# A change to a kernel

A Trainium2 kernel in raw Bass. Each change is traced through the code before it is run; then its result is given, and at the end why.

## The inputs

From the reference program:

~~~python
D_MODEL = 1024
BATCH = 1
SEQ = 256
DEPTH = 2
CHUNK = 64
N_META = 16
Q_BLOCK = 128
EPS = 1e-5
N_A_LAYERS = DEPTH // 2
N_B_LAYERS = DEPTH - N_A_LAYERS
DIFF_HEAD_DIM = 64
DIFF_HEADS = D_MODEL // (2 * DIFF_HEAD_DIM)
DIFF_V_DIM = 2 * DIFF_HEAD_DIM
ROPE_THETA = 500000.0
ROT_DIM = DIFF_HEAD_DIM // 4
MLA_HEADS = D_MODEL // 64
MLA_NOPE = 64
MLA_ROPE = 32
MLA_V = 64
Q_LORA = 3 * D_MODEL // 8
KV_LORA = D_MODEL // 4
MLA_ROPE_THETA = 10000.0
D_FF = 128 * ((8 * D_MODEL // 3 + 127) // 128)
CONV_W = 3
HEAD_DIM = 64
N_HEADS_A = D_MODEL // (2 * HEAD_DIM)
N_HEADS_B = D_MODEL // (2 * HEAD_DIM)
N_KV_B = N_HEADS_B // 4
N_HEADS_C = D_MODEL // HEAD_DIM
WINDOW_B = 128
DILATION_PAIRS = ((128, 1), (512, 4), (2048, 16))
BLOCK = 128
D_FF_2 = 4 * D_MODEL
EPS_2 = 1e-6
EVEN_IN_WIDTH = 3 * N_HEADS_A * HEAD_DIM + N_HEADS_B * HEAD_DIM + 2 * N_KV_B * HEAD_DIM
EVEN_MIX_WIDTH = (N_HEADS_A + N_HEADS_B) * HEAD_DIM
ODD_MIX_WIDTH = N_HEADS_C * HEAD_DIM
def setup_inputs(seed=0):
    out = dict(first_inputs(seed))
    for name, value in second_inputs(seed + 1).items():
        if name != "x":
            out[name + "_2"] = value
    return out
def setup_inputs(seed=0):
    import zlib
    import numpy as np
    out = dict(_drawn_inputs(seed))
    spreads = {}
    factors = {'a_sub_norm': 2.834,
     'kv_norm': 8.0,
     'kv_a_norm': 8.0,
     'b_attn_norm': 8.0,
     'b_q_a_norm': 8.0,
     'ffn_norm': 2.823,
     'ffn_conv_b': 8.0,
     'g_mix_2': 4.286,
     'a_q_gain_2': 8.0,
     'a_k_gain_2': 8.0,
     'b_q_gain_2': 8.0,
     'b_k_gain_2': 8.0,
     'c_q_gain_2': 8.0,
     'c_k_gain_2': 8.0,
     'b_sinks_2': 24.304}
    for name, (base, spread) in spreads.items():
        noise = np.random.default_rng([zlib.crc32(name.encode()), seed]).standard_normal(out[name].shape)
        drawn = base * np.exp(spread * noise) if base else spread * noise
        out[name] = __import__('jax').numpy.asarray(drawn.astype(out[name].dtype))
    for name, factor in factors.items():
        out[name] = (out[name] * factor).astype(out[name].dtype)
    return out
~~~

## The kernel

This version passes the check below. Parts that the changes do not touch are left out, as marked.

~~~python
from contextlib import ExitStack
import numpy as np
import concourse.bass as bass
from concourse import mybir
F32 = mybir.dt.float32
F32R = mybir.dt.float32r
ALU = mybir.AluOpType
ACT = mybir.ActivationFunctionType
AX = mybir.AxisListType
ds = bass.ds
P = 128
D = 1024
META = 16
SEQ = 256
T = META + SEQ
KC = D // P
NF1 = (8 * D // 3 + 127) // 128
FF1 = NF1 * P
FF2 = 4 * D
RAW = 4
SPL = 2
SLOT = 2048
BANK = 512
EPS1, EPS2 = 1e-5, 1e-6
HEAD = 6
LAM_INIT = 0.8 - 0.6
NEG = -1e30
BIG = 3e38
LAG = {"A": 2, "B": 1, "E": 1, "O": 1}
def columns(*parts):
    at, where = 0, {}
    for name, n in parts:
        where[name] = at
        at += n
    return where, at
VEC, NVEC = columns(("a_attn", 8), ("kv", 8), ("b_attn", 8), ("ffn0", 8), ("ffn1", 8), ("final", 8),
# ... lines 37 to 39 left out
CST, NCST = columns(("ident", P), ("upper", P), ("heads", P), ("cosA", T), ("sinA", T), ("cosQ", T),
                    ("sinQ", T), ("cosK", T), ("sinK", T), ("mask1", 416), ("mask2", 384))
LINEARS = (
# ... lines 43 to 71 left out
    before = None
    for name, n, spg, blocks, kcs, mw, row, first, tokens, kind, by in LINEARS:
        st = Part()
        st.name, st.slots, st.spg, st.blocks, st.kcs, st.mw = name, n, spg, blocks, kcs, mw
        st.first, st.n, st.kind, st.by = first, tokens, kind, by
        st.slot0, st.turn, st.before = len(sizes), turn, before
# ... lines 78 to 92 left out
def ge(eng, sem, i, a, c):
    if isinstance(i, int):
        if i * a + c > 0:
            eng.wait_ge(sem, i * a + c)
    else:
        assert c > 0, c
        eng.wait_ge(sem, i * a + c)
def program(nc, tokens, weights, vecs, consts, even_bias, onehot, out):
    ST, SIZES = stages()
    NSLOTS = len(SIZES)
    with ExitStack() as ctx:
        def sem(name):
            return ctx.enter_context(nc.semaphore(name))
        def sb(name, cols, dt=F32):
            return ctx.enter_context(nc.sbuf_tensor(name, [P, cols], dt))
        def overlay(prefix, *tensors):
            with ExitStack() as inner:
                return {n: inner.enter_context(nc.sbuf_tensor(prefix + n, [P, c], dt))
                        for n, c, dt in tensors}
# ... lines 112 to 132 left out
        ROPE = (("tmp", 2 * T, F32), ("shuf", 2 * T, F32), ("rot", 2 * T, F32))
        SOFT = (("S", 3 * 416, F32), ("PT", 2 * 384, F32))
        MET = (("PTm", 2 * 256, F32), ("mS", 3 * 256, F32), ("mst", 64, F32))
# ... lines 136 to 155 left out
        ps = ctx.enter_context(nc.psum_tensor("ps", [P, 8 * BANK], F32))
        def bank(b, lo=0, n=BANK, parts=slice(0, P)):
            return ps[parts, b * BANK + lo:b * BANK + lo + n]
        def c_(name, lo=0, n=None, parts=slice(0, P)):
            at = CST[name] + lo
            return cst[parts, at:at + n]
        def v_(name, k=0, parts=slice(0, P)):
            return vec[parts, VEC[name] + k:VEC[name] + k + 1]
# ... lines 164 to 169 left out
        scored = sem("scored")
# ... lines 171 to 173 left out
        o_turned = sem("o_turned")
# ... lines 175 to 182 left out
        x_rounded = sem("x_rounded")
# ... lines 184 to 199 left out
        x_rest = sem("x_rest")
        maxed = sem("maxed")
# ... lines 202 to 217 left out
        def take(s, n):
            at = count.get(s.name, 0)
            count[s.name] = at + n
            return at
        def norm(gain, e, dim, src, chunks, first, n, dst=None, extra_ssq=True):
            p = Part()
            p.gain, p.eps, p.dim, p.src, p.chunks = gain, e, dim, src, chunks
            p.first, p.n, p.dst, p.rstd = first, n, dst, None
            if extra_ssq:
                p.ssq, p.squared, p.summed = take(ssq, chunks), take(squared, chunks - 1), take(summed, 1)
                p.lned, p.rstd = take(lned, 1), take(rstd_made, 1)
            p.scaled = take(scaled, chunks)
            if dst != "h":
                p.rounded, p.rest = take(x_rounded, chunks), take(x_rest, chunks)
            return p
        def split_x(chunks):
            p = Part()
            p.rounded, p.rest, p.turned = take(x_rounded, chunks), take(x_rest, chunks), take(o_turned, chunks)
            return p
        def hcol(c, first, n):
            return h[:, c * T + first:c * T + first + n]
        def xpair(c, n):
            return x_hi[:, c * T:c * T + n], x_lo[:, c * T:c * T + n]
        def attention(o, name, heads, maps, dv, scale, meta, vunits, vwidth):
            a = Part()
            a.o, a.name, a.heads, a.maps, a.dv = o, name, heads, maps, dv
# ... lines 244 to 264 left out
        N = {}
# ... lines 266 to 306 left out
        GROUP_END = (11, 16)
        E_D, E_A = take(dve_meta, 8), take(act_meta, 16)
        FG_D, FG_A, FG_P = take(dve_meta, 5), take(act_meta, 2), take(pe_meta, 2)
# ... lines 310 to 314 left out
        def qkn_units(st, j, lag):
            first = ST["e_qk" if st.name[0] == "e" else "f_qk"]
            m = st.slot0 + j - first.slot0 - lag
            q = (atE if st.name[0] == "e" else atO).qkn
            return q, range(max(0, 2 * m), max(0, min(q.n, 2 * m + 2)))
        def from_x(ready):
            return (lambda k, n: xpair(k, n)), x_rest, ready
        def from_cols(hi_t, lo_t, stride, s, ready, chunk0=0):
            return (lambda k, n: (hi_t[:, (chunk0 + k) * stride:(chunk0 + k) * stride + n],
                                  lo_t[:, (chunk0 + k) * stride:(chunk0 + k) * stride + n])), s, ready
# ... lines 325 to 344 left out
        def blk(name, i, per_body, k, n):
            t, w, parts = dest[name]
            k += 2 if name == "dq" else 0
            return t[0:parts, ds(i * (per_body * w) + k * w, n)]
        SHUF = {"a_qk": [(p + 8) % 16 if p < 16 else p for p in range(32)],
                "dkr": [(p + 16) % 32 for p in range(32)], "uq": [(p + 16) % 32 for p in range(32)]}
        TAB = {"a_qk": "A", "dkr": "K", "uq": "Q"}
        def rope_buf(st, what, k, parts):
            t = (oA if st.name == "a_qk" else oB)[what]
            return t[0:parts, (k % 2) * T:(k % 2) * T + T]
        def norm_src(n, c):
            if n.src == "h":
                return hcol(c, n.first, n.n)
            c += 2 if n.src == "cq" else 0
            return oB2["c"][:, c * T:c * T + T]
        def norm_dst(n, c):
            if n.dst is None:
                return xpair(c, n.n)
            hi, lo = (oB2["xb_hi"], oB2["xb_lo"]) if n.dst == "xb" else (oB2["c_hi"], oB2["c_lo"])
            c += 2 if n.dst == "cq" else 0
            return hi[:, c * T:c * T + T], lo[:, c * T:c * T + T]
        def qk_of(a, u, m, lo, n):
            if a.name == "A":
                p = slice(64 * m, 64 * m + 64)
                return a.o["qk"][p, u * T + lo:u * T + lo + n], a.o["qk"][p, (8 + u) * T + lo:(8 + u) * T + lo + n]
            if a.name == "B":
                return a.o["q"][0:96, u * T + lo:u * T + lo + n], a.o["k"][0:96, u * T + lo:u * T + lo + n]
            lo -= META
            if a.name == "O":
                p, qb, kb = slice(64 * (u % 2), 64 * (u % 2) + 64), u // 2, 8 + u // 2
            elif u < 8:
                p, qb, kb = slice(64 * (u % 2), 64 * (u % 2) + 64), u // 2, 4 + u // 2
            else:
                g = (u - 8) // 4
                p, qb, kb = slice(64 * g, 64 * g + 64), 8 + (u - 8) % 4, 12
            return (a.o["qk"][p, qb * SEQ + lo:qb * SEQ + lo + n], a.o["qk"][p, kb * SEQ + lo:kb * SEQ + lo + n])
        def v_col(a, u):
            if a.name == "E" and u >= 8:
                return 512 + 64 * ((u - 8) // 4)
            return u * a.dv
        def v_unit(a, u):
            return v_col(a, u) // P
        def stat_col(a, u, m, t):
            return (u * a.maps + m) * 2 + t
        def s_cols(a, u, m, t):
            q0, nk, col = a.tiles[t]
            base = (m * a.bufs + u % a.bufs) * 416
            return base + col, nk
        def vT_of(a, unit, lo, n):
            if a.name == "B":
                return [(slice(64, P), a.o["vT"][64:P, (2 * unit + e) * T + lo:(2 * unit + e) * T + lo + n], e * 64, 64)
                        for e in range(2)]
            st = T if a.meta else SEQ
            lo -= 0 if a.meta else META
            return [(slice(0, P), a.o["vT"][:, unit * st + lo:unit * st + lo + n], 0, P)]
        def v_by(a, u):
            return min(a.vunits, u // a.per + 1)
        def turned_at(a, u):
            if a.maps == 2:
                return range(KC) if u is None else []
            if a.meta:
                return [6, 7] if u is None else [b for b, v in enumerate((10, 11, 12, 13, 16, 17)) if u == v]
            if u is None:
                return [KC - 1]
            return [(u - 4) // 2] if u >= 4 and u % 2 == 0 and u < 4 + 2 * (KC - 1) else []
        block = ctx.enter_context(nc.Block())
        @block.sync
        def _(sp):
# ... lines 413 to 415 left out
            def load(st, i, j):
                s = st.slot0 + j
                n = SIZES[s]
                ge(sp, lo_made, i, 8, 2 * (s - RAW + 1))
                at = (s % RAW) * SLOT
                row = weights[i * 4 + s:i * 4 + s + 1, :, 0:n] if isinstance(i, int) else \
                    weights[ds(i * 4 + s, 1), :, 0:n]
                sp.dma_start(raw[:, at:at + n], row.rearrange("a p n -> (a p) n")).then_inc(landed[s % RAW], 16)
# ... lines 424 to 436 left out
        def _(pe):
            def passes(target, s, w_cols, xs, start, stop, parts=P):
                at = (s % SPL) * SLOT
                hi = w_hi[:, at + w_cols.start:at + w_cols.stop]
                lo = w_lo[:, at + w_cols.start:at + w_cols.stop]
                pe.matmul(target, hi, xs[0], start=start, stop=False)
                pe.matmul(target, hi, xs[1], start=False, stop=False)
                return pe.matmul(target, lo, xs[0], start=False, stop=stop)
            def slot(st, i, j, first):
                operand, x_sem, x_at = src[st.name]
                s = st.slot0 + j
# ... lines 448 to 457 left out
                for c, b in order:
# ... lines 459 to 480 left out
                    if c == st.kcs - 1:
                        mm.then_inc(done, 1)
            def linear(st):
                if st.before:
# ... lines 485 to 501 left out
            def head_sums(q, units):
                for u in units:
                    pe.wait_ge(n_sq, q.at + u + 1)
                    if u >= 2:
                        pe.wait_ge(n_ln, q.at + u - 1)
                    pe.matmul(bank(5 + u % 2, 0, SEQ), c_("heads", 0, P), q.o["nsq"][:, (u % 2) * SEQ:(u % 2 + 1) * SEQ],
                              start=True, stop=True).then_inc(head_sq, 1)
            def norm_sum(n):
                pe.wait_ge(ssq, n.ssq + n.chunks)
                pe.matmul(bank(4, 0, n.n), ones[:, :], acc[:, 0:n.n], start=True, stop=True).then_inc(summed, 1)
            def forget_gate(st):
                pe.wait_ge(lo_made, 2 * (st.slot0 + 1))
                at = (st.slot0 % SPL) * SLOT
                for c in range(KC):
                    pe.wait_ge(x_rest, N["mix1"].rest + c + 1)
                for t in range(2):
                    for c in range(KC):
# ... lines 519 to 523 left out
                        mm = pe.matmul(to, hi_x, lo_w, start=False, stop=c == KC - 1)
                mm.then_inc(done, 1)
            def forget_sums():
                lf = oO["lf"]
                pe.wait_ge(dve_meta, FG_D + 3)
                pe.matmul(bank(4, 0, 16), c_("upper", 0, P), lf[:, 0:16], start=True, stop=True)
                pe.matmul(bank(4, 16, 16), ones[:, :], lf[:, 0:16], start=True, stop=False)
                pe.matmul(bank(4, 16, 16), c_("upper", 0, P), lf[:, 16:32], start=False, stop=True).then_inc(pe_meta, 1)
                to = slice(0, 16)
                pe.matmul(bank(7, 0, P, to), lf[:, 0:16], c_("upper", 0, P), start=True, stop=True)
                pe.matmul(bank(7, P, P, to), lf[:, 0:16], ones[:, :], start=True, stop=False)
                pe.matmul(bank(7, P, P, to), lf[:, 16:32], c_("upper", 0, P), start=False, stop=True).then_inc(pe_meta, 1)
            def turn_v(a, unit):
                if unit >= 1:
                    pe.wait_ge(v_out, a.v_out + unit)
                if a.meta and unit == v_by(a, a.meta_at[0]):
                    pe.wait_ge(dve_meta, a.md + 2)
                if a.meta and unit == v_by(a, a.meta_at[1]):
                    pe.wait_ge(act_meta, a.ma + 2)
                if a.meta and unit == v_by(a, a.meta_at[2]):
                    pe.wait_ge(act_meta, a.ma + 3)
                widths = [(META + t * P, P, t * P) for t in range(2)] + ([(0, META, 2 * P)] if a.meta else [])
                for lo, n, col in widths:
                    for parts, view, shift, w in vT_of(a, unit, lo, n):
                        tr = pe.transpose(bank(7, col + shift, w, slice(0, n)), view,
                                          cst[parts, CST["ident"] + parts.start:CST["ident"] + parts.stop])
                tr.then_inc(v_turned, 1)
            def scores(a, u):
                for m in range(a.maps):
                    if u >= 2:
                        pe.wait_ge(maxed, a.maxed + 2 * (a.maps * (u - 2) + m + 1))
                    for t, (q0, nk, col) in enumerate(a.tiles):
                        q, _ = qk_of(a, u, m, q0, P)
                        _, k = qk_of(a, u, m, a.off, nk)
                        to = bank(m * 2 + u % 2, col, nk)
                        gate = a.name == "O"
                        mm = pe.matmul(to, q, k, start=True, stop=not gate)
                        if gate:
                            mm = pe.matmul(to, oO["onehot"][0:16, u * P:u * P + P], oO["cT"][0:16, 0:nk],
                                           start=False, stop=True)
                    mm.then_inc(scored, 1)
            def turn_p(a, u):
                if a.maps == 2:
                    pe.wait_ge(combined, a.combined + u + 1)
                else:
                    pe.wait_ge(exped, a.exped + 2 * (u + 1))
                if u >= 1:
                    pe.wait_ge(pt_out, a.pt_out + u)
                    if a.meta:
                        pe.wait_ge(ptm_out, a.ptm_out + u)
                for t in range(2):
                    col, nk = s_cols(a, u, 0, t)
                    lo = 0
                    if a.meta:
                        pe.transpose(bank(5, t * P, P, slice(0, META)), a.o["S"][:, col:col + META], c_("ident", 0, P))
                        lo = META
                    tr = pe.transpose(bank(4, t * P, P), a.o["S"][:, col + lo:col + lo + P], c_("ident", 0, P))
                    if t == 1:
                        tr = pe.transpose(bank(4, 2 * P, P), a.o["S"][:, col + lo + P:col + lo + 2 * P], c_("ident", 0, P))
                tr.then_inc(turned, 1)
            def mix(a, u):
                pe.wait_ge(pt_out, a.pt_out + u + 1)
# ... lines 586 to 591 left out
                for t in range(2):
# ... lines 593 to 598 left out
                    for x, (l, r) in enumerate(parts):
                        mm = pe.matmul(bank(6, t * a.dv, a.dv), l, r, start=x == 0, stop=x == len(parts) - 1)
                mm.then_inc(mixed, 1)
            def meta_queries(a, u):
                if u in a.meta_at:
                    pe.wait_ge(v_out, a.v_out + v_by(a, u))
                if u == a.meta_at[0]:
                    for m in range(a.maps):
                        for v in range(a.heads):
                            q, k = qk_of(a, v, m, 0, META)
                            mm = pe.matmul(bank(7, (m * a.heads + v) * META, META, slice(0, META)), q, k, start=True, stop=True)
                        if m < a.maps - 1:
                            mm.then_inc(row_turn, 1)
                            pe.wait_ge(row_turn, 1)
                    mm.then_inc(pe_meta, 1)
                if u == a.meta_at[1]:
                    pe.wait_ge(dve_meta, a.md + 4 + a.maps)
                    for v in range(a.heads):
                        tr = pe.transpose(bank(7, v * META, META, slice(0, META)), a.o["mS"][0:META, v * META:(v + 1) * META],
                                          cst[0:META, CST["ident"]:CST["ident"] + META])
                    tr.then_inc(pe_meta, 1)
                if u in a.meta_at[2:]:
                    e, n = a.meta_at[2:].index(u), a.heads // 2
                    if e == 1:
                        pe.wait_ge(act_meta, a.ma + 3)
                    for v in range(e * n, (e + 1) * n):
                        mm = pe.matmul(bank(7, v % n * a.dv, a.dv, slice(0, META)), a.o["mS"][0:META, 256 + v * META:256 + (v + 1) * META],
                                       a.o["Vm"][0:META, v * a.dv:(v + 1) * a.dv], start=True, stop=True)
                    mm.then_inc(pe_meta, 1)
            def turn_o(a, x, b):
                if b >= 2:
                    pe.wait_ge(x_rest, x.rest + b - 1)
                elif a.maps == 2:
                    pe.wait_ge(maxed, a.maxed + 2 * a.maps * a.heads)
                if a.maps == 2:
                    pe.wait_ge(dve_meta, a.md + GROUP_END[b // 4])
                else:
                    pe.wait_ge(o_out, a.o_out + 2 * (b + 1))
                    if a.meta:
                        pe.wait_ge(act_meta, a.ma + 3 + b // 4)
                base = 0
                if a.meta:
                    base = META
                    pe.transpose(bank(2 + b % 2, 0, META), a.o["Om"][0:META, b * P:b * P + P],
                                 cst[0:META, CST["ident"]:CST["ident"] + META])
                for t in range(2):
                    tr = pe.transpose(bank(2 + b % 2, base + t * P, P), a.o["O"][:, t * D + b * P:t * D + b * P + P],
                                      c_("ident", 0, P))
                tr.then_inc(o_turned, 1)
            def attend(a, x):
                for u in range(a.heads + a.lag + 1):
                    if u < a.heads:
                        if u % a.per == 0 and u // a.per < a.vunits:
                            turn_v(a, u // a.per)
                        scores(a, u)
                    if a.lag <= u < a.heads + a.lag:
                        turn_p(a, u - a.lag)
                    if u > a.lag:
                        mix(a, u - a.lag - 1)
                    if a.meta:
                        meta_queries(a, u)
                    for b in turned_at(a, u + 1 - a.lag):
                        turn_o(a, x, b)
                for b in turned_at(a, None):
                    turn_o(a, x, b)
# ... lines 664 to 719 left out
        def _(act):
            def split(s0, i, half, st=None, turns=0):
                n = SIZES[s0] if not isinstance(i, int) else SIZES[s0 + 4 * i]
                if half == 0:
                    ge(act, landed[s0 % RAW], i, 16, 16 * (s0 // RAW + 1))
                    if st is not None:
                        ge(act, done, i, st.per_body, st.turn + turns)
                a, b = (0, n // 2) if half == 0 else (n // 2, n)
                to, fr = (s0 % SPL) * SLOT, (s0 % RAW) * SLOT
                act.activation(w_hi[:, to + a:to + b], raw[:, fr + a:fr + b], ACT.Copy).then_inc(hi_made, 1)
            def blocks_of(st, i, j):
                if st.spg == 2:
                    return [j // 2] if j % 2 else []
                return list(range(j * st.per, j * st.per + st.width[j] // st.mw))
            def slot(st, i, j):
# ... lines 735 to 738 left out
                else:
                    for k in ks:
                        if st.kind in ("rope", "copy"):
# ... lines 742 to 746 left out
                            else:
                                to = blk(st.name, i, pb, k, st.n)
                            act.activation(to, bank(b, 0, st.n, slice(0, st.mw)), ACT.Copy).then_inc(freedA, 1)
                        if st.kind == "kv":
                            ge(act, done, i, pb, st.turn + k + 1)
                            act.activation(oB["k"][0:64, k * T:k * T + T], bank(k % 4, 0, T, slice(0, 64)),
                                           ACT.Copy).then_inc(freedA, 1)
                        if st.kind == "relu2":
                            ge(act, done, i, pb, st.turn + k + 1)
# ... lines 756 to 768 left out
                if st.kind == "relu2":
                    for k in ks:
                        ge(act, gated, i, pb, st.gated + k + 1)
                        act.activation(oG["g_hi"][:, ds(i * (pb * SEQ) + k * SEQ, SEQ)], oG["gate"][:, (k % 2) * SEQ:(k % 2 + 1) * SEQ],
                                       ACT.Copy).then_inc(g_rounded, 1)
            def gated_a(st, i, j):
                ge(act, done, i, 8, st.turn + 2 * j + 1)
                ge(act, conved, i, 12, st.conved + 3 * (j - 1))
                lo = 2 if st.layer == 0 else 0
                at = (j % 2) * (T + 2) + lo
                act.activation(oF["abuf"][:, at:at + st.n], bank(2 * j % 4, 0, st.n), ACT.Copy).then_inc(freedA, 1)
            def gated_silu(st, i, j):
                n = T if st.layer == 0 else SEQ
                ge(act, conved, i, 12, st.conved + 3 * (j + 1))
                ge(act, gated, i, 4, st.gated + j - 1)
                at = (j % 2) * T
                act.activation(oF["silu"][:, at:at + n], oF["conv"][:, at:at + n], ACT.Silu).then_inc(silued, 1)
            def gated_hi(st, i, j):
                n = T if st.layer == 0 else SEQ
                ge(act, gated, i, 4, st.gated + j + 1)
                act.activation(oF["g_hi"][:, ds(i * (4 * T) + j * T, n)], oF["gate"][:, (j % 2) * T:(j % 2) * T + n],
                               ACT.Copy).then_inc(g_rounded, 1)
            def linear(st):
                if st.loops:
                    with act.Fori(0, st.loops) as i:
                        for j in range(4):
                            slot(st, i, j)
                for j in range(4 * st.loops, st.slots):
                    slot(st, 0, j)
                    if st.name in ("e_qk", "e_v", "f_qk", "f_v"):
                        head_squares(*qkn_units(st, j, 0))
                        head_rstd(*qkn_units(st, j, 1))
            def head_squares(q, units):
                for u in units:
                    b = (u % 2) * SEQ
                    act.wait_ge(freedD, q.ready + u + 1)
                    if u >= 2:
                        act.wait_ge(head_sq, q.at + u - 1)
                    act.activation(q.o["nsq"][:, b:b + SEQ], q.o["qk"][:, u * SEQ:u * SEQ + SEQ], ACT.Square).then_inc(n_sq, 1)
            def head_rstd(q, units):
# ... lines 809 to 815 left out
                for u in units:
                    b = (u % 2) * SEQ
                    act.wait_ge(n_ln, q.at + u + 1)
                    if u >= 2:
                        act.wait_ge(qk_done, q.at + u - 1)
                    act.activation(q.o["nrs"][:, b:b + SEQ], q.o["nln"][:, b:b + SEQ], ACT.Exp, scale=-0.5).then_inc(n_rs, 1)
            def norm_rstd(n):
                act.wait_ge(summed, n.summed + 1)
                act.activation(ln_v[:, 0:n.n], bank(4, 0, n.n), ACT.Ln, scale=1.0 / n.dim,
                               bias=eps[:, n.eps:n.eps + 1]).then_inc(lned, 1)
                act.wait_ge(lned, n.lned + 1)
                act.activation(rstd[:, 0:n.n], ln_v[:, 0:n.n], ACT.Exp, scale=-0.5).then_inc(rstd_made, 1)
            def norm_hi(n):
                for c in range(n.chunks):
                    act.wait_ge(scaled, n.scaled + c + 1)
                    act.activation(norm_dst(n, c)[0], xn[:, (c % 2) * T:(c % 2) * T + n.n], ACT.Copy).then_inc(x_rounded, 1)
            def probs(a, u):
                for m in range(a.maps):
                    for t in range(2):
                        col, nk = s_cols(a, u, m, t)
                        k = stat_col(a, u, m, t)
                        act.wait_ge(maxed, a.maxed + k + 1)
                        view = a.o["S"][:, col:col + nk]
                        act.activation(view, view, ACT.Exp, scale=-1.0, bias=nmax[:, k:k + 1],
# ... lines 840 to 845 left out
            def v_store(a, unit):
                act.wait_ge(v_turned, a.v_turned + unit + 1)
                to = a.o["V"][:, 0:2 * a.vwidth].rearrange("p (t c) -> p t c", t=2)[:, :, unit * P:unit * P + P]
                cp = act.activation(to, bank(7, 0, 2 * P).rearrange("p (t c) -> p t c", t=2), ACT.Copy)
                if a.meta:
                    cp = act.activation(a.o["Vm"][0:META, unit * P:unit * P + P], bank(7, 2 * P, P, slice(0, META)), ACT.Copy)
                cp.then_inc(v_out, 1)
            def o_store(a, u):
                act.wait_ge(mixed, a.mixed + u + 1)
                act.wait_ge(rdened, a.rdened + u + 1)
                for t in range(2):
                    k = stat_col(a, u, 0, t)
                    to = t * D + u * a.dv
                    cp = act.activation(a.o["O"][:, to:to + a.dv], bank(6, t * a.dv, a.dv), ACT.Copy,
                                        scale=rden[:, k:k + 1])
                cp.then_inc(o_out, 1)
            def x_round(a, x, b):
                n = T if a.meta else SEQ
                act.wait_ge(o_turned, x.turned + b + 1)
                gain = lam[:, 6:7] if a.maps == 2 else 1.0
                act.activation(xpair(b, n)[0], bank(2 + b % 2, 0, n), ACT.Copy, scale=gain).then_inc(x_rounded, 1)
            def meta_queries(a, u):
                if u == 2:
                    act.wait_ge(dve_meta, a.md + 2)
                    act.activation(a.o["mS"][0:META, 0:256], a.o["mS"][0:META, 0:256], ACT.Exp, scale=a.scale).then_inc(act_meta, 1)
                if u == a.meta_at[1]:
                    act.wait_ge(pe_meta, a.mp + 2)
                    act.activation(a.o["mS"][0:META, 256:256 + a.heads * META], bank(7, 0, a.heads * META, slice(0, META)),
                                   ACT.Copy).then_inc(act_meta, 1)
                if u in a.meta_at[2:]:
                    e = a.meta_at[2:].index(u)
                    act.wait_ge(pe_meta, a.mp + 3 + e)
                    act.activation(a.o["Om"][0:META, e * 512:e * 512 + 512], bank(7, 0, 512, slice(0, META)), ACT.Copy)\
                       .then_inc(act_meta, 1)
            def o_norms(a, g):
                act.wait_ge(o_sq, 8 * (g + 1))
                act.wait_ge(dve_meta, a.md + 8 + 5 * g)
                st = oA["ost"][:, 12 * g:12 * g + 12]
                act.activation(st, st, ACT.Ln, scale=1.0 / 128, bias=eps[:, 0:1]).then_inc(act_meta, 1)
                act.wait_ge(act_meta, a.ma + 5 + 2 * g)
                act.activation(st, st, ACT.Exp, scale=-0.5).then_inc(act_meta, 1)
            def attend(a, x):
                for u in range(a.heads + a.lag + 1):
                    if u < a.heads:
                        if u % a.per == 0 and u // a.per < a.vunits:
                            v_store(a, u // a.per)
                        probs(a, u)
                    if u > a.lag:
                        o_store(a, u - a.lag - 1)
                    if a.meta:
                        meta_queries(a, u)
                    for b in turned_at(a, u + 1 - a.lag):
                        x_round(a, x, b)
                if a.maps == 2:
                    for g in range(2):
                        o_norms(a, g)
                for b in turned_at(a, None):
                    x_round(a, x, b)
            def lambdas():
                act.wait_ge(dve_meta, 2)
                act.activation(lam[:, 2:4], lam[:, 0:2], ACT.Exp).then_inc(act_meta, 1)
            act.preload_act_table_set("natural_log_exp_and_others")
            act.nop().then_inc(silued, HEAD)
            for s in range(SPL):
                for half in range(2):
                    split(s, 0, half)
            act.wait_ge(consts_in, 48)
            act.wait_ge(set_up, 2)
            lambdas()
            norm_rstd(N["a_attn"])
# ... lines 916 to 960 left out
            act.wait_ge(dve_meta, FG_D + 1)
            act.activation(oO["ez"][:, :], oO["az"][:, :], ACT.Exp, scale=-1.0).then_inc(act_meta, 1)
            act.wait_ge(dve_meta, FG_D + 2)
            act.activation(oO["az"][:, :], oO["ez"][:, :], ACT.Ln).then_inc(act_meta, 1)
# ... lines 965 to 973 left out
        def _(dve):
            def split(s0, i, half):
                n = SIZES[s0] if not isinstance(i, int) else SIZES[s0 + 4 * i]
                ge(dve, hi_made, i, 8, 2 * s0 + half + 1)
                a, b = (0, n // 2) if half == 0 else (n // 2, n)
                to, fr = (s0 % SPL) * SLOT, (s0 % RAW) * SLOT
                dve.tensor_tensor(w_lo[:, to + a:to + b], raw[:, fr + a:fr + b],
                                  w_hi[:, to + a:to + b].bitcast(F32), ALU.subtract).then_inc(lo_made, 1)
            def slot(st, i, j):
                pb = 2 if st.spg == 2 else 4 * st.per
# ... lines 984 to 1018 left out
            def rotate(st, i, pb, k):
                tmp, shuf, rot = (rope_buf(st, n, k, st.mw) for n in ("tmp", "shuf", "rot"))
                ge(dve, freedA, i, pb, st.freed["A"] + k + 1)
                dve.stream_shuffle(shuf, tmp, SHUF[st.name]).then_inc(shuffled, 1)
                ge(dve, shuffled, i, pb, st.rope + k + 1)
                dve.tensor_tensor(shuf, shuf, c_("sin" + TAB[st.name], 0, T, slice(0, st.mw)), ALU.mult).then_inc(sined, 1)
                ge(dve, sined, i, pb, st.rope + k + 1)
                ge(dve, cosed, i, pb, st.rope + k + 1)
                to = kr[0:32, :] if st.name == "dkr" else blk(st.name, i, pb, k, T)
                dve.tensor_tensor(to, shuf, rot, ALU.add).then_inc(roped, 1)
            def convolve(st, i, j):
                n = T if st.layer == 0 else SEQ
                ab, cv = (j % 2) * (T + 2), (j % 2) * T
                to = oF["conv"][:, cv:cv + n]
                def tap(q):
                    at = VEC["conv_w"] + (st.layer * 3 + q) * NF1
                    return vec[:, ds(i * 4 + (at + j), 1)]
# ... lines 1036 to 1044 left out
            def gate(st, i, j):
                n = T if st.layer == 0 else SEQ
                at = (j % 2) * T
                ge(dve, done, i, 8, st.turn + 2 * j + 2)
                ge(dve, silued, i, 4, st.silued + j + 1)
                ge(dve, g_rest, i, 4, st.g_rest + j - 1)
                dve.tensor_tensor(oF["gate"][:, at:at + n], bank((2 * j + 1) % 4, 0, n), oF["silu"][:, at:at + n],
                                  ALU.mult).then_inc(gated, 1)
                ge(dve, g_rounded, i, 4, st.g_rounded + j + 1)
                hid = i * (4 * T) + j * T
                dve.tensor_tensor(oF["g_lo"][:, ds(hid, n)], oF["gate"][:, at:at + n],
                                  oF["g_hi"][:, ds(hid, n)].bitcast(F32), ALU.subtract).then_inc(g_rest, 1)
# ... lines 1057 to 1069 left out
            def head_scale(q, units):
                for u in units:
                    dve.wait_ge(n_rs, q.at + u + 1)
                    view = q.o["qk"][:, u * SEQ:u * SEQ + SEQ]
                    dve.scalar_tensor_tensor(view, view, v_(q.gain, u), q.o["nrs"][:, (u % 2) * SEQ:(u % 2 + 1) * SEQ],
                                             ALU.mult, ALU.mult).then_inc(qk_done, 1)
            def norm_scale(n):
                if n.rstd is not None:
                    dve.wait_ge(rstd_made, n.rstd + 1)
                def scale(c):
                    if n.dst != "h":
                        ge(dve, x_rest, 0, 0, n.rest + max(0, c - 1))
                    to = hcol(c, n.first, n.n) if n.dst == "h" else xn[:, (c % 2) * T:(c % 2) * T + n.n]
                    dve.scalar_tensor_tensor(to, norm_src(n, c), v_(n.gain, c), rstd[:, 0:n.n],
                                             ALU.mult, ALU.mult).then_inc(scaled, 1)
                def rest(c):
                    hi, lo = norm_dst(n, c)
                    dve.wait_ge(x_rounded, n.rounded + c + 1)
                    dve.tensor_tensor(lo, xn[:, (c % 2) * T:(c % 2) * T + n.n], hi.bitcast(F32),
                                      ALU.subtract).then_inc(x_rest, 1)
                scale(0)
                for c in range(1, n.chunks):
# ... lines 1092 to 1096 left out
            def maxima(a, u):
                for m in range(a.maps):
                    dve.wait_ge(scored, a.scored + u * a.maps + m + 1)
                    if u >= a.bufs:
                        dve.wait_ge(turned, a.turned + u - a.bufs + 1)
                    for t, (q0, nk, bcol) in enumerate(a.tiles):
# ... lines 1103 to 1115 left out
                        dve.tensor_tensor_reduce(a.o["S"][:, col:col + nk], bank(m * 2 + u % 2, bcol, nk), table,
                                                 -a.scale, start, ALU.add, ALU.min, nmax[:, k:k + 1]).then_inc(maxed, 1)
            def store_p(a, u):
                dve.wait_ge(turned, a.turned + u + 1)
                if u >= 2:
                    dve.wait_ge(mixed, a.mixed + u - 1)
                dve.tensor_copy(a.o["PT"][:, (u % 2) * 384:(u % 2) * 384 + 384], bank(4, 0, 384)).then_inc(pt_out, 1)
                if a.meta:
                    dve.tensor_copy(a.o["PTm"][0:META, (u % 2) * 256:(u % 2) * 256 + 256],
                                    bank(5, 0, 256, slice(0, META))).then_inc(ptm_out, 1)
            def weights_of(a, u):
# ... lines 1127 to 1133 left out
                if a.maps == 2:
# ... lines 1135 to 1138 left out
                    for t in range(2):
                        c1, nk = s_cols(a, u, 0, t)
                        c2, _ = s_cols(a, u, 1, t)
                        op = dve.scalar_tensor_tensor(a.o["S"][:, c1:c1 + nk], a.o["S"][:, c2:c2 + nk],
                                                      lam_t[:, 2 * (u % 2) + t:2 * (u % 2) + t + 1],
                                                      a.o["S"][:, c1:c1 + nk], ALU.mult, ALU.add)
                    op.then_inc(combined, 1)
            def o_squares(a, u):
                dve.wait_ge(o_out, a.o_out + u + 1)
                for t in range(2):
                    if u:
                        dve.wait_ge(o_sq, 2 * u + t - 1)
                    o = a.o["O"][:, t * D + u * P:t * D + u * P + P]
                    dve.tensor_tensor_reduce(a.o["oqm"][:, t * P:t * P + P], o, o, 1.0, 0.0, ALU.mult, ALU.add,
                                             a.o["ost"][:, 12 * (u // 4) + 4 * t + u % 4:12 * (u // 4) + 4 * t + u % 4 + 1]).then_inc(o_sq, 1)
            def x_rest_of(a, x, b):
                n = T if a.meta else SEQ
                hi, lo = xpair(b, n)
                dve.wait_ge(x_rounded, x.rounded + b + 1)
                ps_x = bank(2 + b % 2, 0, n)
                if a.maps == 2:
                    dve.scalar_tensor_tensor(lo, ps_x, lam[:, 6:7], hi.bitcast(F32), ALU.mult, ALU.subtract).then_inc(x_rest, 1)
                else:
                    dve.tensor_tensor(lo, ps_x, hi.bitcast(F32), ALU.subtract).then_inc(x_rest, 1)
            def meta_queries(a, u):
                m3 = a.o["mS"][0:META, 0:256].rearrange("p (h k) -> p h k", k=META)
                at = a.md
                def stat(n, lo):
                    return a.o["mst"][0:META, lo:lo + n].unsqueeze(2).broadcast_to([META, n, META])
                if u == a.meta_at[0]:
                    dve.wait_ge(pe_meta, a.mp + 1)
                    s3 = bank(7, 0, 256, slice(0, META)).rearrange("p (h k) -> p h k", k=META)
                    dve.tensor_reduce(a.o["mst"][0:META, 0:16], s3, AX.X, ALU.max).then_inc(dve_meta, 1)
                    dve.wait_ge(dve_meta, at + 1)
                    dve.tensor_tensor(m3, s3, stat(16, 0), ALU.subtract).then_inc(dve_meta, 1)
                if u == 3:
                    dve.wait_ge(act_meta, a.ma + 1)
                    dve.tensor_reduce(a.o["mst"][0:META, 16:32], m3, AX.X, ALU.add).then_inc(dve_meta, 1)
                    dve.wait_ge(dve_meta, at + 3)
                    dve.reciprocal(a.o["mst"][0:META, 32:48], a.o["mst"][0:META, 16:32]).then_inc(dve_meta, 1)
                    dve.wait_ge(dve_meta, at + 4)
                    dve.tensor_tensor(m3, m3, stat(16, 32), ALU.mult).then_inc(dve_meta, 1)
                    if a.maps == 2:
                        dve.wait_ge(dve_meta, at + 5)
                        dve.scalar_tensor_tensor(a.o["mS"][0:META, 0:P], a.o["mS"][0:META, P:2 * P], lam[0:META, 5:6],
                                                 a.o["mS"][0:META, 0:P], ALU.mult, ALU.add).then_inc(dve_meta, 1)
            def meta_squares(a, g):
                at = a.md + 6 + 5 * g
                half = a.o["Om"][0:META, g * 512:g * 512 + 512]
                sq_m = a.o["oqm"][0:META, 256 + 256 * g:768 + 256 * g]
                if g == 1:
                    dve.wait_ge(dve_meta, at - 3)
                dve.wait_ge(act_meta, a.ma + 3 + g)
                dve.tensor_tensor(sq_m, half, half, ALU.mult).then_inc(dve_meta, 1)
                dve.wait_ge(dve_meta, at + 1)
                dve.tensor_reduce(a.o["ost"][0:META, 12 * g + 8:12 * g + 12], sq_m.rearrange("p (h c) -> p h c", c=P),
                                  AX.X, ALU.add).then_inc(dve_meta, 1)
            def o_scale(a, g):
                dve.wait_ge(act_meta, a.ma + 6 + 2 * g)
                for t, (o, col, n) in enumerate(((a.o["O"], 0, P), (a.o["O"], D, P), (a.o["Om"], 0, META))):
                    o3 = o[0:n, col + g * 512:col + g * 512 + 512].rearrange("p (h c) -> p h c", c=P)
                    st = a.o["ost"][0:n, 12 * g + 4 * t:12 * g + 4 * t + 4].unsqueeze(2).broadcast_to([n, 4, P])
                    dve.tensor_tensor(o3, o3, st, ALU.mult).then_inc(dve_meta, 1)
            def attend(a, x):
                for u in range(a.heads + a.lag + 2):
                    if u < a.heads:
                        maxima(a, u)
                    if a.lag == 2 and 1 <= u <= a.heads:
                        weights_of(a, u - 1)
                    if a.lag <= u < a.heads + a.lag:
                        store_p(a, u - a.lag)
                    if a.lag == 1 and u < a.heads:
                        weights_of(a, u)
                    if a.meta:
                        meta_queries(a, u)
                    if a.maps == 2 and u >= a.lag + 2:
                        o_squares(a, u - a.lag - 2)
                    if u >= a.lag:
                        for b in turned_at(a, u - a.lag):
                            x_rest_of(a, x, b)
                if a.maps == 2:
                    meta_squares(a, 0)
                    o_scale(a, 0)
                    meta_squares(a, 1)
                    o_scale(a, 1)
                for b in turned_at(a, None):
                    x_rest_of(a, x, b)
            for s in (conved, gated, g_rest):
                dve.nop().then_inc(s, HEAD)
            dve.wait_ge(consts_in, 48)
            for q in range(2):
                at = VEC["lam"] + 128 * q
                dve.tensor_tensor_reduce(lam_t[:, 0:64], vec[:, at:at + 64], vec[:, at + 64:at + 128], 1.0, 0.0,
                                         ALU.mult, ALU.add, lam[:, q:q + 1]).then_inc(dve_meta, 1)
                dve.wait_ge(dve_meta, q + 1)
            dve.tensor_scalar(lam_t[:, 40:48], vec[:, VEC["sink"]:VEC["sink"] + 8], -1.0, None, ALU.mult).then_inc(dve_meta, 1)
            dve.wait_ge(act_meta, 1)
            dve.tensor_tensor(lam[:, 4:5], lam[:, 3:4], lam[:, 2:3], ALU.subtract).then_inc(dve_meta, 1)
            dve.wait_ge(dve_meta, 4)
# ... lines 1238 to 1299 left out
        def _(pool):
# ... lines 1301 to 1313 left out
            def cosines(st):
                def one(i, k):
                    ge(pool, freedA, i, 8, st.freed["A"] + k + 1)
                    ge(pool, roped, i, 8, st.rope + k - 1)
                    pool.tensor_tensor(rope_buf(st, "rot", k, st.mw), rope_buf(st, "tmp", k, st.mw),
                                       c_("cos" + TAB[st.name], 0, T, slice(0, st.mw)), ALU.mult).then_inc(cosed, 1)
                for k in range(st.blocks):
                    one(0, k)
            def residual_squares(n, st):
                squares(n, freedD, st.freed["D"], st.step)
# ... lines 1324 to 1347 left out
            for u in range(16):
                if u == 0:
                    pool.wait_ge(done, ST["e_qk"].turn)
                if u >= 4:
                    pool.wait_ge(maxed, atE.maxed + 2 * (u - 3))
                pool.dma_start(oE["bias"][:, (u % 4) * 384:(u % 4) * 384 + 384], even_bias[u]).then_inc(bias_ring[u % 4], 16)
            residual_squares(N["mlp0"], ST["e_o"])
# ... lines 1355 to 1358 left out
            for u in range(16):
                if u >= 4:
                    pool.wait_ge(maxed, atO.maxed + 2 * (u - 3))
                for t, (_, nk, col) in enumerate(atO.tiles):
                    view = oO["bias"][:, (u % 4) * 384 + col:(u % 4) * 384 + col + nk]
# ... lines 1364 to 1366 left out
def pack_weights(w):
    ST, SIZES = stages()
    packed = np.zeros((len(SIZES), P, SLOT), np.float32)
    for st in ST.values():
        m = w[st.name]
        for j in range(st.slots):
            block, part = divmod(j, st.spg)
            lo = block * st.per * st.mw
            rows = slice(part * st.kcs * P, (part + 1) * st.kcs * P)
            sub = m[rows, lo:lo + st.width[j]].reshape(st.kcs, P, st.width[j])
            packed[st.slot0 + j, :, :st.kcs * st.width[j]] = sub.transpose(1, 0, 2).reshape(P, -1)
    return packed
def rope_rows(theta, half):
    inv = (1.0 / (np.float32(theta) ** (np.arange(half, dtype=np.float32) / half))).astype(np.float32)
    ang = np.arange(T, dtype=np.float32)[None, :] * inv[:, None]
    cos, sin = np.cos(ang), np.sin(ang)
    return np.concatenate([cos, cos]), np.concatenate([-sin, sin])
def constants():
    cst = np.zeros((P, NCST), np.float32)
    def put(name, a, row=0):
        cst[row:row + a.shape[0], CST[name]:CST[name] + a.shape[1]] = a
# ... lines 1388 to 1404 left out
    both = lambda m: np.concatenate([m[:P, :P], m[P:]], axis=1)
# ... lines 1406 to 1420 left out
    def put(name, a, at=0):
        vec[:, VEC[name] + at:VEC[name] + at + a.shape[1]] = a
    col = lambda v: v.reshape(-1, P).T
# ... lines 1424 to 1439 left out
def kernel(**inputs):
# ... lines 1441 to 1464 left out
    args = [nc.dram_tensor("in_" + k, a.shape, F32, kind="ExternalInput").ap() for k, a in arrays.items()]
    out = nc.dram_tensor("out", (KC, P, SEQ), F32, kind="ExternalOutput").ap()
# ... lines 1467 to 1471 left out
~~~

## The check

Each version is built for the chip and then run in the instruction-level simulator with its race detector on. The run must end, and the outputs must be finite and agree with the reference within bounds. A version can fail by a data race, a semaphore race, a deadlock, NaN or inf, wrong values, a read of memory that it has not written, or a refusal by the build. The simulator fills memory that was never written with NaN and refuses most reads of bytes that still belong to an earlier tile.

## Change 1, to the kernel above

~~~diff
--- before.py
+++ after.py
@@ -397,6 +397,8 @@
             st = T if a.meta else SEQ
             lo -= 0 if a.meta else META
             return [(slice(0, P), a.o["vT"][:, unit * st + lo:unit * st + lo + n], 0, P)]
+        def o_banks(a):
+            return (0, 4) if a.maps == 2 else (2, 2)
         def v_by(a, u):
             return min(a.vunits, u // a.per + 1)
         def turned_at(a, u):
@@ -626,8 +628,10 @@
                                        a.o["Vm"][0:META, v * a.dv:(v + 1) * a.dv], start=True, stop=True)
                     mm.then_inc(pe_meta, 1)
             def turn_o(a, x, b):
-                if b >= 2:
-                    pe.wait_ge(x_rest, x.rest + b - 1)
+                first, banks = o_banks(a)
+                to = first + b % banks
+                if b >= banks:
+                    pe.wait_ge(x_rest, x.rest + b + 1 - banks)
                 elif a.maps == 2:
                     pe.wait_ge(maxed, a.maxed + 2 * a.maps * a.heads)
                 if a.maps == 2:
@@ -639,10 +643,10 @@
                 base = 0
                 if a.meta:
                     base = META
-                    pe.transpose(bank(2 + b % 2, 0, META), a.o["Om"][0:META, b * P:b * P + P],
+                    pe.transpose(bank(to, 0, META), a.o["Om"][0:META, b * P:b * P + P],
                                  cst[0:META, CST["ident"]:CST["ident"] + META])
                 for t in range(2):
-                    tr = pe.transpose(bank(2 + b % 2, base + t * P, P), a.o["O"][:, t * D + b * P:t * D + b * P + P],
+                    tr = pe.transpose(bank(to, base + t * P, P), a.o["O"][:, t * D + b * P:t * D + b * P + P],
                                       c_("ident", 0, P))
                 tr.then_inc(o_turned, 1)
             def attend(a, x):
@@ -863,7 +867,7 @@
                 n = T if a.meta else SEQ
                 act.wait_ge(o_turned, x.turned + b + 1)
                 gain = lam[:, 6:7] if a.maps == 2 else 1.0
-                act.activation(xpair(b, n)[0], bank(2 + b % 2, 0, n), ACT.Copy, scale=gain).then_inc(x_rounded, 1)
+                act.activation(xpair(b, n)[0], bank(o_banks(a)[0] + b % o_banks(a)[1], 0, n), ACT.Copy, scale=gain).then_inc(x_rounded, 1)
             def meta_queries(a, u):
                 if u == 2:
                     act.wait_ge(dve_meta, a.md + 2)
@@ -897,9 +901,10 @@
                     for b in turned_at(a, u + 1 - a.lag):
                         x_round(a, x, b)
                 if a.maps == 2:
-                    for g in range(2):
-                        o_norms(a, g)
+                    o_norms(a, 0)
                 for b in turned_at(a, None):
+                    if a.maps == 2 and b == 2:
+                        o_norms(a, 1)
                     x_round(a, x, b)
             def lambdas():
                 act.wait_ge(dve_meta, 2)
@@ -1155,7 +1160,7 @@
                 n = T if a.meta else SEQ
                 hi, lo = xpair(b, n)
                 dve.wait_ge(x_rounded, x.rounded + b + 1)
-                ps_x = bank(2 + b % 2, 0, n)
+                ps_x = bank(o_banks(a)[0] + b % o_banks(a)[1], 0, n)
                 if a.maps == 2:
                     dve.scalar_tensor_tensor(lo, ps_x, lam[:, 6:7], hi.bitcast(F32), ALU.mult, ALU.subtract).then_inc(x_rest, 1)
                 else:
@@ -1216,12 +1221,14 @@
                     if u >= a.lag:
                         for b in turned_at(a, u - a.lag):
                             x_rest_of(a, x, b)
+                    if a.maps == 2 and u == a.heads + 1:
+                        meta_squares(a, 0)
                 if a.maps == 2:
-                    meta_squares(a, 0)
                     o_scale(a, 0)
                     meta_squares(a, 1)
-                    o_scale(a, 1)
                 for b in turned_at(a, None):
+                    if a.maps == 2 and b == 2:
+                        o_scale(a, 1)
                     x_rest_of(a, x, b)
             for s in (conved, gated, g_rest):
                 dve.nop().then_inc(s, HEAD)
~~~

### Trace

1. The hunks in order.
- `o_banks(a)`: `(0, 4)` for `maps == 2` (layer A), `(2, 2)` otherwise.
- `turn_o`: target bank becomes `first + b % banks`; the reuse wait becomes `x.rest + b + 1 - banks` from `b >= banks`. Touches PSUM banks 0 to 3, `x_rest`, `maxed`.
- The transposes in `turn_o` write `bank(to, ...)`.
- `x_round` (ACT) reads the new bank.
- ACT `attend`: `o_norms(a, 1)` moves from before all rounds to just before block 2. Touches `ost`, `act_meta`, `o_sq`, `dve_meta`.
- `x_rest_of` (DVE) reads the new bank.
- DVE `attend`: `meta_squares(a, 0)` moves into trip `u == a.heads + 1`; `o_scale(a, 1)` moves to just before block 2. Touches `oqm`, `ost`, `O`, `Om`, `dve_meta`.

2. For maps of 1, does `turn_o` change? Banks 2: `to = 2 + b % 2`, and the wait is `x.rest + b + 1 - 2 = x.rest + b - 1` from `b >= 2`. Both match the old text exactly. Layers B, E and O are untouched.

3. Layer A, entry to the banks. `scores` writes `bank(m * 2 + u % 2, ...)`: map 0 uses 0 and 1, map 1 uses 2 and 3. DVE `maxima` reads these, two increments of `maxed` per map and head. With 8 heads, `turn_o` for b = 0..3 waits `a.maxed + 2 * 2 * 8 = +32`, which is the last reader of all four banks. Entry is closed by the `elif` line.

4. Layer A, reuse inside the turn. b = 4 goes to bank 0 and waits `x.rest + 1`: `x_rest_of(0)` done. That instruction itself waits `x_rounded + 1`, so both ACT and DVE have finished bank 0. b = 5, 6, 7 wait +2, +3, +4 for banks 1, 2, 3. The three places use the same formula, so names agree. Reuse among the eight turns is correct.

5. Counting `dve_meta` from `a.md`: `meta_queries` makes 6 (max, subtract, sum, reciprocal, multiply, combine). `meta_squares(0)` makes 7 and 8, `o_scale(0)` 9 to 11, `meta_squares(1)` 12 and 13, `o_scale(1)` 14 to 16. The order among them is unchanged, so `GROUP_END = (11, 16)` still names the ends. `meta_squares(1)` waits `at - 3 = md + 8` before overwriting `oqm` 512:768, read by the first reduction; this holds.

6. Can `meta_squares(0)` in DVE trip 9 block the others? It waits `act_meta` at `ma + 3`, the first `Om` copy. ACT and PE reach their last trip, u = 10, needing from DVE `store_p(7)`, issued in trip 9 before `meta_squares`, and `weights_of(7)`, issued in trip 8. Maxima ended in trip 7. The remaining DVE work, `o_squares(6)` and `(7)`, is awaited only by `o_norms(1)`. The places in `meta_at` are left out, but they can only be served inside those PE and ACT trips, and no later DVE trip feeds them. No cycle.

7. Does the early `meta_squares(0)` collide with later `o_squares`? The squares write `oqm` 0:256 and `ost` columns 12 to 19 for heads 4 to 7. `meta_squares(0)` writes `oqm` 256:768 and `ost` 8:12. `o_norms(0)` rewrites 0:12 after `o_sq` 8 and `md + 8`. Disjoint.

8. The interleaved tail. ACT: `o_norms(0)` gives `ma + 5`, `ma + 6`. DVE: `o_scale(0)` waits `ma + 6`, reaches `md + 11`, then `meta_squares(1)` reaches `md + 13`. PE turns blocks 0 to 3 on `md + 11`. ACT rounds 0 and 1, DVE takes their rests, ACT runs `o_norms(1)` (waits `o_sq` 16 and `md + 13`, both met), giving `ma + 8`. DVE `o_scale(1)` waits `ma + 8` and reaches `md + 16`. PE block 4 then passes. Block 2 on ACT needs only `o_turned + 3`. No deadlock, and `O` group 1 is not turned before it is scaled.

9. Now the exit from banks 0 and 1. Layer A previously turned only in 2 and 3; now blocks 4 and 5 leave their transposes in banks 0 and 1. Which PE instruction next writes bank 0, and what does it wait for? After `attend`, the output projection takes `x_hi`/`x_lo`. Its source is `from_x(ready)`, which passes `x_rest` and a base, and `slot` runs `for c, b in order:`. `forget_gate` shows chunk-wise waits on the same semaphore: `pe.wait_ge(x_rest, N["mix1"].rest + c + 1)`. The waits and bank expression in `slot` are left out.

10. What is printed of the linears' banks: `bank(k % 4, 0, T, ...)` for kv, `bank(2 * j % 4, ...)` and `bank((2 * j + 1) % 4, ...)` for the gated stage. These linears therefore start in bank 0, with their next block in bank 1. A 2048-column slot with 8 chunks holds 256 weight columns, two 128-row blocks, so the first slot of a 1024-input projection would use banks 0 and 1. The old choice of 2 and 3 for the turns is disjoint from exactly those.

11. Following the PE queue: `turn_o(7)` waits only `x.rest + 4`, that is blocks 0 to 3. PE then reaches the projection's chunk 0, whose operand needs only `x.rest + 1`. Its `start=True` matmul into bank 0 can go while `x_round(4)` and `x_rest_of(4)` still have bank 0 to read; those finish at `x.rest + 5`. Bank 1 has the same exposure until `x.rest + 6`. Freed counters of an earlier linear would not cover it, because the new readers increment only `x_rounded` and `x_rest`.

12. Would anything printed order it? The diff adds no wait after the turns. Only an unseen wait for all eight chunks before the first matmul would close it. The Trainium skill's PSUM page says TensorE writing a bank and quadrant while ScalarE or VectorE reads it is a collision that the hardware does not arbitrate; it asks for semaphores by bank. Besides the collision, the transposed block 4 would be overwritten.

13. Legality of operands: the same transposes with 16 + 256 = 272 fp32 columns, inside a 512-column bank; ACT and DVE reads from PSUM are of one tensor each. Nothing is refused.

14. Weighing: the reordered norms, counts and turn-to-turn reuse all close. The handover of banks 0 and 1 from the turns to the projection's first slot has no printed wait, and chunk-wise starting makes the overlap expected. The forecast is an unordered PSUM access, with some room for a hidden full wait in `slot` or `linear`.

Verdict before the run: it fails with a data race (chance of passing: 31 in 100).

### Result

The version failed with a data race.

~~~text
PsumBankConflict: PSUM bank conflict (core 0): PE WRITE(ps) and the earlier Activation READ(ps) both use PSUM bank 0, partitions 0-31, and nothing orders them: the earlier instruction is Activation instruction #140 and engine PE is only synchronized with Activation instructions through #139.
Prior Instruction I-10137 : ACT Activation wait:S[o_turned]>=5 out=[dt.float32r@x_hi_set+1088:[[2176, 128], [1, 272]]] in=[dt.float32@ps_set:[[4096, 128], [1, 272]], 0, dt.float32@lam_set+6:[[8, 128], [1, 1]], 0] func=ActivationFunctionType.Copy  update:S[x_rounded]++1
Current Instruction I-1575 :  PE Matmult wait:S[x_rest]>=9 out=[dt.float32@ps_set:[[4096, 128], [1, 272]]] in=[dt.float32r@x_hi_set:[[2176, 128], [1, 272]], dt.float32r@w_hi_set:[[4096, 128], [1, 128]]] start_tensor_calc=True stop_tensor_calc=False tile_size=(128, 128) tile_position=(0, 0) 
~~~

## Trying a fix

Step 11 found this fault. The Matmult waits `x_rest` >= 9, the first chunk's rest, while Activation #140, the round waiting `o_turned` >= 5, reads block 4 in bank 0. The PE queue must wait for rests 5 and 6 before banks 0 and 1 are rewritten.

~~~diff
--- before.py
+++ after.py
@@ -666,4 +666,6 @@
                 for b in turned_at(a, None):
                     turn_o(a, x, b)
+                if a.maps == 2:
+                    pe.wait_ge(x_rest, x.rest + KC - 2)
             pe.wait_ge(consts_in, 48)
             pe.wait_ge(set_up, 2)
~~~

`KC - 2` is 6, so blocks 4 and 5 have been read by ACT and DVE before the projection starts. All eight turns are already queued, so the wait cannot close a cycle. Banks 2 and 3 are likely first rewritten in the second slot, after all eight chunks. A different hidden block order, or a fault in the moved norms that the stop hid, remains the risk; it looks small. Chance of passing: 91 in 100.

The patched version passed the check.

The run confirms that the added wait orders the reads before the projection, and no later fault showed; the patched version was not run on a chip. It cures the fault. The change stays whole, but bank 0 needs only rest 5, so the first matmul now waits for one rest more than its own bank requires. The try's cases for bank 1 and for banks 2 and 3 rest on left-out lines. No other printed place needs mending.

## Why change 1 failed

The deciding rule is in the Trainium skill's PSUM page: a TensorE write and a ScalarE read of one bank and quadrant must be ordered. Before the change the turns of layer A used banks 2 and 3 only, so the projection's first write into bank 0 met no reader of a turned block.

The page says that the hardware does not arbitrate and that colliding reads mostly return wrong data, so on a chip the result could be wrong. No chip run is shown.

The trace in hindsight. The forecast was right. Step 11 decided it, with steps 9 and 10 supplying the banks.

Three slips, all harmless. Step 11, "`turn_o(7)` waits only `x.rest + 4`": it also waits `dve_meta` a.md + 16, but `o_scale(1)` reaches that before DVE's `x_rest_of(2)`. Step 6, "awaited only by `o_norms(1)`": `o_squares(7)` itself waits `o_sq` 13 and 14. Step 12, "Only an unseen wait for all eight chunks": by step 11's own counts rests 5 and 6 are enough for banks 0 and 1, and the patch waits for no more than six.

Step 10's first-slot banks and step 12's absent full wait rested on left-out lines. Step 9's example does not support chunk-wise starting: `forget_gate` waits for all eight chunks before its first matmul. The message settles bank 0 and the early start. The exposure of bank 1 in step 11 is not shown by the message, nor by the pass of the patched version, whose one wait covers both banks.

To carry over. When a change moves PSUM staging to other banks, check the next writer of each bank as well as reuse inside the loop: the last readers of a bank must be ordered before the next write to the same bank and quadrant, whichever stage makes it.
